# A change to a kernel

A Trainium2 kernel in Tile. Each change is traced through the code before it is run; then its result is given, and at the end why.

## The inputs

From the reference program:

~~~python
D_MODEL = 1024
BATCH = 1
SEQ = 512
DEPTH = 2
MEM_LEN = 256
HEAD_DIM = 64
N_CONV_GROUPS = 6
CONV_CH = N_CONV_GROUPS * HEAD_DIM
CONV_WIDTH = 31
N_Q_HEADS = 6
N_KV_HEADS = 2
SWA_Q = N_Q_HEADS * HEAD_DIM
SWA_KV = N_KV_HEADS * HEAD_DIM
WINDOW = 128
BLOCK = 128
N_MEM_HEADS = 4
MEM_W = N_MEM_HEADS * HEAD_DIM
D_MIX = CONV_CH + SWA_Q + MEM_W
D_IN = 2 * CONV_CH + SWA_Q + 2 * SWA_KV + MEM_W
D_FF = 2816
ROPE_THETA = 10000.0
EPS = 1e-6
kernel_name = "hymba_style_conformer_swa_memory_macaron"
_drawn_inputs = setup_inputs
def setup_inputs(seed: int = 0) -> dict:
    key = jax.random.key(seed)
    ks = iter(jax.random.split(key, 32))
    f32 = jnp.float32
    def w(shape, fan_in):
        return jax.random.normal(next(ks), shape, f32) * (fan_in ** -0.5)
    def gain(shape):
        return 1.0 + 0.02 * jax.random.normal(next(ks), shape, f32)
    def bias(shape):
        return 0.02 * jax.random.normal(next(ks), shape, f32)
    L = DEPTH
    x = jax.random.normal(next(ks), (BATCH, SEQ, D_MODEL), f32)
    mem = jax.random.normal(next(ks), (BATCH, MEM_LEN, D_MODEL), f32)
    positions = jnp.broadcast_to(jnp.arange(SEQ, dtype=jnp.int32)[None, :], (BATCH, SEQ))
    return {
        "x": x,
        "mem": mem,
        "positions": positions,
        "ffn1_norm": gain((L, D_MODEL)),
        "ffn1_w1": w((L, D_MODEL, D_FF), D_MODEL),
        "ffn1_w3": w((L, D_MODEL, D_FF), D_MODEL),
        "ffn1_w2": w((L, D_FF, D_MODEL), D_FF),
        "mix_norm": gain((L, D_MODEL)),
        "w_in": w((L, D_MODEL, D_IN), D_MODEL),
        "conv_w": w((L, CONV_WIDTH, CONV_CH), CONV_WIDTH),
        "conv_b": bias((L, CONV_CH)),
        "conv_ln_g": gain((L, CONV_CH)),
        "conv_ln_b": bias((L, CONV_CH)),
        "swa_q_norm": gain((L, HEAD_DIM)),
        "swa_k_norm": gain((L, HEAD_DIM)),
        "swa_sinks": jax.random.normal(next(ks), (L, N_Q_HEADS), f32),
        "mem_norm": gain((L, D_MODEL)),
        "w_mem_kv": w((L, D_MODEL, 2 * MEM_W), D_MODEL),
        "mem_q_norm": gain((L, HEAD_DIM)),
        "mem_k_norm": gain((L, HEAD_DIM)),
        "w_out": w((L, D_MIX, D_MODEL), D_MIX),
        "ffn2_norm": gain((L, D_MODEL)),
        "ffn2_w1": w((L, D_MODEL, D_FF), D_MODEL),
        "ffn2_w3": w((L, D_MODEL, D_FF), D_MODEL),
        "ffn2_w2": w((L, D_FF, D_MODEL), D_FF),
        "final_norm": gain((L, D_MODEL)),
    }
def setup_inputs(seed=0):
    import zlib
    import numpy as np
    out = dict(_drawn_inputs(seed))
    spreads = {}
    factors = {'ffn1_norm': 4.298,
     'mix_norm': 4.484,
     'conv_ln_g': 4.572,
     'conv_ln_b': 5.1,
     'swa_q_norm': 8.0,
     'swa_k_norm': 8.0,
     'swa_sinks': 27.8,
     'mem_norm': 8.0,
     'mem_q_norm': 8.0,
     'mem_k_norm': 8.0,
     'ffn2_norm': 5.182,
     'conv_b': 2.765}
    for name, (base, spread) in spreads.items():
        noise = np.random.default_rng([zlib.crc32(name.encode()), seed]).standard_normal(out[name].shape)
        drawn = base * np.exp(spread * noise) if base else spread * noise
        out[name] = __import__('jax').numpy.asarray(drawn.astype(out[name].dtype))
    for name, factor in factors.items():
        out[name] = (out[name] * factor).astype(out[name].dtype)
    return out
~~~

## The kernel

This version passes the check below. Parts that the changes do not touch are left out, as marked.

~~~python
import math
from contextlib import ExitStack, nullcontext
import numpy as np
import concourse.bass as bass
import concourse.tile as tile
from concourse import mybir
from concourse._compat import with_exitstack
F32 = mybir.dt.float32
F32R = mybir.dt.float32r
I32 = mybir.dt.int32
AF = mybir.ActivationFunctionType
ALU = mybir.AluOpType
AX = mybir.AxisListType
ALL = slice(None)
P = 128
D = 1024
S = 512
L = 2
MEM = 256
KD = D // P
NT = S // P
FF = 2816
NF = FF // P
QUARTERS = ((0, 6), (6, 6), (12, 6), (18, 4))
CC = 3
TAPS = 31
PAD = TAPS - 1
CCH = 384
NH = 6
NM = 4
HD = 64
EPS = 1e-6
NEG = -1e30
HEADS = (0, 3, 1, 4, 2, 5)
N_FFN1, N_MIX, N_FFN2, N_FIN, N_MEM = range(5)
UNIT = 1024
NC_SMALL = CC * TAPS + 3 * CC
ROW = 4 * HD + NH
PI2 = 2.0 * math.pi
MAGIC = 12582912.0
ORDER = "c00 c01 c10 c11 q0 q1 q2 q3 Q0 c20 Q1 c21 Q2 v0 v1 Q3 g0 V1 v2 v3 a t s"
ALONE = 13
EARLY = 59
LATER = (1, 3, 3, 3, 1, 2, 2, 1, 1, 2)
def cut(v, bits):
    m, e = math.frexp(v)
    return math.ldexp(math.floor(m * 2**bits), e - bits)
def parts(v):
    a = cut(v, 12)
    b = cut(v - a, 12)
    return a, b, float(np.float32(v - a - b))
@with_exitstack
def trunk(ctx: ExitStack, tc: tile.TileContext, xT, memT, pos, w1a, w3a, w2a, w1b, w3b, w2b,
          wconv, wqk, wvm, wmem, wout, gains, small, rows, consts, out):
    nc = tc.nc
    V, G, A, T = nc.vector, nc.gpsimd, nc.scalar, nc.tensor
    const = ctx.enter_context(tc.tile_pool(name="const", bufs=1))
    res = ctx.enter_context(tc.tile_pool(name="res", bufs=1))
    wst = ctx.enter_context(tc.tile_pool(name="wst", bufs=4))
    gp = ctx.enter_context(tc.tile_pool(name="gp", bufs=4))
    tmp = ctx.enter_context(tc.tile_pool(name="tmp", bufs=4))
    sml = ctx.enter_context(tc.tile_pool(name="sml", bufs=4))
    ps_mm = ctx.enter_context(tc.tile_pool(name="ps_mm", bufs=3, space=bass.MemoryType.PSUM))
    ps_ax = ctx.enter_context(tc.tile_pool(name="ps_ax", bufs=2, space=bass.MemoryType.PSUM))
    turn, tail, hold = [0], [None], {}
    def queued():
        return tc.issue_after(tail[0].ins)
    def mm():
        turn[0] += 1
        return bank([P, S], "mm" if turn[0] % 4 else "cf")
    def bank(shape, tag):
        if tag == "mm":
            return ps_mm.tile(shape, F32, tag=tag, name=tag)
        return ps_ax.tile(shape, F32, tag=tag, name=tag, bufs=1 if tag == "cf" else 2)
    def tm(name, tag="t", bufs=None):
        return tmp.tile([P, S], F32, tag=tag, name=name, **({"bufs": bufs} if bufs else {}))
    def sm(n, name, tag="s", bufs=9):
        return sml.tile([P, 8], F32, tag=tag, name=name, bufs=bufs)[:, 0:n]
    def raw_tile(src, cols):
        raw = wst.tile([P, UNIT], F32, tag="raw", name="raw", bufs=3)
        nc.sync.dma_start(raw[:, 0:cols], src)
        return raw
    h = res.tile([P, KD, S], F32, name="h")
    gn = const.tile([P, L, 5, KD], F32, name="gn")
    nc.sync.dma_start(gn, gains)
    first = []
    for w in (w1a, w3a):
        first.append(wst.tile([P, UNIT], F32, tag="raw", name="raw", bufs=3))
# ... lines 89 to 95 left out
    cst = const.tile([P, P + 256 + 32], F32, name="cst")
# ... lines 97 to 100 left out
    par = const.tile([P, L, NC_SMALL], F32, name="par")
    nc.sync.dma_start(par, small)
    rw = const.tile([P, L, ROW], F32, name="rw")
    nc.sync.dma_start(rw, rows)
    posi = const.tile([P, NT], I32, name="posi")
    nc.sync.dma_start(posi, pos)
    onesq = const.tile([P, P], F32, name="onesq")
    V.memset(onesq, 1.0)
    nhalf = const.tile([P, 8], F32, name="nhalf")
    V.memset(nhalf, -0.5)
    ypad = const.tile([P, CC, PAD + S], F32, name="ypad")
    G.memset(ypad[:, :, 0:PAD], 0.0)
    onec = onesq[:, 0:1]
    A.activation(sm(1, "silu"), onec, AF.Silu)
    nsink = const.tile([P, L, NH], F32, name="nsink")
    V.tensor_scalar(out=nsink, in0=rw[:, :, 4 * HD : 4 * HD + NH], scalar1=-1.0, scalar2=None, op0=ALU.mult)
    def split(hi, lo, x, on):
        a = A.activation(hi, x, AF.Copy)
        return a, on.tensor_tensor(out=lo, in0=x, in1=hi.bitcast(F32), op=ALU.subtract)
    def split_by_dma(hi, lo, x, src):
        A.activation(hi, x, AF.Copy)
        A.activation(lo, x, AF.Copy, scale=-1.0)
        G.dma_start(lo, src, accum_op=ALU.add)
    def split_scaled(hi, lo, x, col):
        a = A.activation(hi, x, AF.Copy, scale=col)
        V.scalar_tensor_tensor(out=lo, in0=x, scalar=col, in1=hi.bitcast(F32), op0=ALU.mult, op1=ALU.subtract)
        return a
    def pair():
        return (wst.tile([P, UNIT], F32R, tag="whi", name="whi"), wst.tile([P, UNIT], F32R, tag="wlo", name="wlo"))
    def weights(src, cols, on, own=None):
        hi, lo = own or pair()
        if first:
            raw = first.pop(0)
            for c in halves:
                split(hi[:, c], lo[:, c], raw[:, c], V)
            return hi, lo
        raw = raw_tile(src, cols)
        if on is G:
            split_by_dma(hi[:, 0:cols], lo[:, 0:cols], raw[:, 0:cols], src)
        else:
            split(hi[:, 0:cols], lo[:, 0:cols], raw[:, 0:cols], on)
        return hi, lo
    def mm3(ps, a, b, first, last, **more):
        T.matmul(ps, a[0], b[0], start=first, stop=False, **more)
        T.matmul(ps, a[0], b[1], start=False, stop=False, **more)
        tail[0] = T.matmul(ps, a[1], b[0], start=False, stop=last, **more)
    def at(p, *idx):
        return tuple(x[idx] for x in p)
    def blk(k, n=P):
        return slice(k * n, (k + 1) * n)
    def project(ps, w, x, ks=range(KD)):
        for k in ks:
            mm3(ps, at(w, ALL, blk(k)), at(x, ALL, k, ALL), k == 0, k == KD - 1)
    def rsq(v, n, r=None):
        r = sm(n, f"rsq{n}") if r is None else r
        rsq.at = G.tensor_tensor(out=r, in0=v, in1=nhalf[:, 0:n], op=ALU.pow)
        return r
    def col_sums(st, tag="cf"):
        ss = bank([P, 4], tag)
        for i, x in enumerate(st.sums):
            for t in range(st.n // P):
                tail[0] = T.matmul(ss[:, t : t + 1], x[:, blk(t)], onec, start=i == t == 0, stop=i == len(st.sums) - 1, skip_group_check=True)
        return ss
    def rms_cols(st, width, tag="cf", out=None):
        ss, n = col_sums(st, tag), st.n // P
        v = sm(n, f"ms{n}")
        st.ms = V.tensor_scalar(out=v, in0=ss[:, 0:n], scalar1=1.0 / width, scalar2=EPS, op0=ALU.mult, op1=ALU.add)
        return rsq(v, n, out)
    def spread(r):
        pr = bank([P, S], "pt")
        for t in range(NT):
            tail[0] = T.matmul(pr[:, blk(t)], r[:, t : t + 1].to_broadcast([P, P]), ident, start=True, stop=True)
        return pr
    def kept(pr, tag, on=A):
        R = res.tile([P, S], F32, tag=tag, name=tag)
        if on is A:
            kept.at = A.activation(R, pr, AF.Copy)
        else:
            on.tensor_copy(R, pr)
        return R
    class Stat:
        def __init__(self, tag, n=S, on=None):
            self.sums, self.tag, self.n, self.on = [], tag, n, on
        def square(self, out, src, scale):
            if self.on:
                return self.on.tensor_tensor(out=out, in0=src, in1=src, op=ALU.mult)
            return A.activation(out, src, AF.Square, scale=scale)
        def add(self, src, scale=1.0, last=False):
            if not self.sums:
                self.sums.append(res.tile([P, S], F32, tag=self.tag, name=self.tag)[:, 0 : self.n])
                self.at = self.square(self.sums[0], src, scale)
                return
            sq = tm("sq", "sq", 2)[:, 0 : self.n]
            self.at = self.square(sq, src, scale)
            if last:
                self.sums.append(sq)
            else:
                V.tensor_tensor(out=self.sums[0], in0=self.sums[0], in1=sq, op=ALU.add)
    def operand():
        return (res.tile([P, KD, S], F32R, tag="xhi", name="xhi"), res.tile([P, KD, S], F32R, tag="xlo", name="xlo"))
    class Next:
        def __init__(self, gain, *stats):
            self.x, self.gain, self.stats = operand(), gain, stats
        def __call__(self, d):
            self.at = split_scaled(self.x[0][:, d, :], self.x[1][:, d, :], h[:, d, :], self.gain[:, d : d + 1])
            for s, scale in self.stats:
                s.add(h[:, d, :], 1.0 if scale is None else scale[:, d : d + 1])
    QW = 512
    QT = 256
    PLAIN = 4
    def normed(gain, R):
        n = [gp.tile([P, 2, S], F32, tag=("ghi", "glo")[i % 2], name="n") for i in range(KD // 2)]
        for k in range(KD):
            V.scalar_tensor_tensor(out=n[k // 2][:, k % 2], in0=h[:, k, :], scalar=gain[:, k : k + 1], in1=R, op0=ALU.mult, op1=ALU.mult)
        return n
    class Seven:
        def __init__(self, n):
            self.n = n
            self.m = {}
        def quarter(self, half, i, t):
            return self.n[2 * half + i][:, :, blk(t, QT)]
        def first(self):
            near = (res.tile([P, 3, 4, QT], F32R, tag="nsh", name="mh"), res.tile([P, 3, 4, QT], F32R, tag="nsl", name="ml"))
            for i, j in enumerate((1, 2, 6)):
                self.m[j] = at(near, ALL, i)
            self.plain(1, 0, 0)
            self.plain(2, 1, 0)
            f = self.sum((0, 1), (1, 1), ALU.subtract)
            self.sum(f, (0, 0), ALU.subtract, f)
            self.cut(6, f)
        def sum(self, a, b, op, out=None):
            out = tmp.tile([P, UNIT], F32, tag="g", name="msum", bufs=2) if out is None else out
            for i in range(2):
                z = out[:, blk(i, 512)].rearrange("p (k t) -> p k t", k=2)
                V.tensor_tensor(out=z, in0=self.quarter(a[0], i, a[1]) if isinstance(a, tuple) else z, in1=self.quarter(b[0], i, b[1]), op=op)
            return out
        def plain(self, j, half, t):
            for i in range(2):
                hi, lo = at(self.m[j], ALL, blk(i, 2))
                split(hi, lo, self.quarter(half, i, t), V)
        def cut(self, j, f):
            hi, lo = (x.rearrange("p k t -> p (k t)") for x in self.m[j])
            split(hi, lo, f, V)
        def rest(self):
            far = tuple(x.rearrange("p k (u t) -> p (k u) t", t=QT) for x in operand())
            for i, j in enumerate((3, 5, 7, 4)):
                self.m[j] = at(far, ALL, blk(i, 4))
            self.plain(3, 1, 1)
            self.cut(5, self.sum((0, 0), (0, 1), ALU.subtract))
            f = self.sum((1, 1), (0, 1), ALU.subtract)
            self.cut(7, f)
            self.sum(f, (0, 0), ALU.add, f)
            self.sum(f, (1, 0), ALU.subtract, f)
            self.cut(4, f)
    def gated_pair():
        return (gp.tile([P, 2, S], F32R, tag="ghi", name="ghi"), gp.tile([P, 2, S], F32R, tag="glo", name="glo"))
    def gated():
        p = gated_pair()
        return [at(p, ALL, i, ALL) for i in range(2)]
    def unit(x):
        p = pair()
        split(p[0], p[1], x, V)
        return p
    def up_pair(l, w13, f, M):
        raw = [raw_tile(w13[i][l, f], D) for i in range(2)]
        X = []
        for i in range(2):
            x = wst.tile([P, UNIT], F32, tag="aux", name="wsum", bufs=3)
# ... lines 269 to 271 left out
        z = wst.tile([P, UNIT], F32, tag="raw", name="raw", bufs=3)
# ... lines 273 to 276 left out
        x0, x1 = blk(0, QT), blk(1, QT)
        def product(ps, w, half, j, first=False):
            for k in range(4):
                mm3(ps, at(w, ALL, blk(4 * half + k)), at(M.m[j], ALL, k), first and k == 0, k == 3, skip_group_check=True)
        u, g = (tmp.tile([P, 2, S], F32, tag=t, name=t, bufs=n) for t, n in (("u", 1), ("g", 2)))
        part = [tm("part", "sq", 2) for _ in range(2)]
        to = (u, g)
        def add(out, a, b):
            V.tensor_tensor(out=out, in0=a, in1=b, op=ALU.add)
        for i in range(2):
            w = unit(raw[i])
            product(xy[i][:, x0], w, 0, 1, first=True)
            product(xy[i][:, x1], w, 1, 2)
            A.activation(part[i], xy[i], AF.Copy)
# ... lines 291 to 293 left out
        for i in range(2):
            w = unit(raw[i])
            product(xy[i][:, x0], w, 0, 6)
            A.activation(part[i][:, x1], xy[i][:, x0], AF.Copy)
            product(zv[i][:, x0], w, 1, 3, first=True)
        for i in range(2):
            w = unit(X[i])
# ... lines 301 to 308 left out
        out = gated()
        for n, sign in enumerate((1.0, -1.0)):
            A.activation(u[:, n], u[:, n], AF.Silu, scale=sign)
        M.gated = V.tensor_tensor(out=g, in0=g, in1=u, op=ALU.mult)
        for n, sign in enumerate((1.0, -1.0)):
            hi, lo = out[n]
            A.activation(hi, g[:, n], AF.Copy, scale=sign)
            V.scalar_tensor_tensor(out=lo, in0=g[:, n], scalar=sign, in1=hi.bitcast(F32), op0=ALU.mult, op1=ALU.subtract)
        return out
    def ffn(l, w13, w2, x, sums, factors, last, at_product, aside=None, closing=None):
        def up(f, i):
            ps = bank([P, S], "po" if 2 * f + i in (3, 4) else "mm")
            with ExitStack() as held:
                for o in hold.get(2 * f + i, ()):
                    held.enter_context(tc.issue_after(o.ins))
                w = weights(w13[i][l, f], 1024, V if f == 0 or f < 3 and l == 0 and w13[0] is w1a else G)
            project(ps, w, x)
            return ps
        def gate(pp, R, u, g, hi, lo):
            V.tensor_tensor(out=u, in0=pp[0], in1=R, op=ALU.mult)
            A.activation(u, u, AF.Silu)
            V.tensor_tensor(out=g, in0=pp[1], in1=R, op=ALU.mult)
            V.tensor_tensor(out=g, in0=g, in1=u, op=ALU.mult)
            split(hi, lo, g, V)
        g, products = {}, []
        for f in range(0, PLAIN, 2):
            g[f], g[f + 1] = gated()
        if first:
            w = [weights(None, 1024, V) for _ in range(2)]
            products = [bank([P, S], "mm") for _ in range(2)]
            for k in range(KD):
                for i in range(2):
                    mm3(products[i], at(w[i], ALL, blk(k)), at(x, ALL, k, ALL), k == 0, k == KD - 1)
        while len(products) < at_product:
            products.append(up(len(products) // 2, len(products) % 2))
        with queued():
            r = sums()
        with queued():
            products.append(up(at_product // 2, at_product % 2))
        with queued():
            gain, R, after = factors(r)
        M = Seven(normed(gain, R))
        with queued():
            for f in range(0, PLAIN, 2):
                u, v = (tmp.tile([P, 2, S], F32, tag=t, name=t, bufs=n) for t, n in (("u", 1), ("g", 2)))
                for j in range(2):
                    while len(products) < 2 * (f + j) + 2:
                        products.append(up(len(products) // 2, len(products) % 2))
                    gate(products[2 * (f + j) :], R, u[:, j], v[:, j], *g[f + j])
                if not f:
                    M.first()
        M.rest()
        hold.clear()
        for q, (f0, nf) in enumerate(QUARTERS):
            ahead = 2 if q + 1 < len(QUARTERS) else 0
            for f in range(f0, f0 + nf + ahead, 2):
                if f not in g:
                    g[f], g[f + 1] = up_pair(l, w13, f, M)
                    if f == PLAIN:
# ... lines 368 to 370 left out
            def begin(d):
                w = weights(w2[l, d, :, f0 * P : (f0 + nf) * P], nf * P, V)
                ps = bank([P, S], "mm")
                for j in range(nf - 2):
                    mm3(ps, at(w, ALL, blk(j)), g[f0 + j], j == 0, False)
                begun.append((ps, w))
            for d in range(KD if ahead or not closing else KD - 2):
                while len(begun) < (d + 1 if ahead or d else 3):
                    with nullcontext() if ahead or d else queued():
                        begin(len(begun))
                ps, w = begun[d]
                for j in range(nf - 2, nf):
                    mm3(ps, at(w, ALL, blk(j)), g[f0 + j], False, j == nf - 1)
                if not q and rescale:
                    with tc.issue_after((added if d else M.gated).ins):
                        rescale(d)
# ... lines 387 to 394 left out
    cs = const.tile([P, NT, 32], F32, name="cs")
    sn = const.tile([P, NT, 32], F32, name="sn")
    def rope_tables():
        n = [P, NT, 32]
        w1, w2 = (ypad[:, c, PAD:] for c in range(2))
        a, a1, a0, k, r, q, z, ang = (x[:, blk(i)].rearrange("p (t e) -> p t e", t=NT) for x in (w1, w2) for i in range(4))
        def rnd(dst, src, mul):
            V.tensor_scalar(out=dst, in0=src, scalar1=mul, scalar2=MAGIC, op0=ALU.mult, op1=ALU.add)
            V.tensor_scalar(out=dst, in0=dst, scalar1=-MAGIC, scalar2=None, op0=ALU.add)
        def mad(dst, x, c, y):
            V.scalar_tensor_tensor(out=dst, in0=x, scalar=c, in1=y, op0=ALU.mult, op1=ALU.add)
# ... lines 406 to 408 left out
        C = parts(PI2)
# ... lines 410 to 416 left out
        for x, unit in ((a0, 4096.0), (a1, 4096.0 * 1024.0)):
            Q = parts(math.fmod(unit, PI2))
# ... lines 419 to 426 left out
        def fold(dst, shift):
            V.tensor_scalar(out=dst, in0=r, scalar1=shift, scalar2=None, op0=ALU.add)
            rnd(k, dst, 1.0 / PI2)
            for c in C:
                mad(dst, k, -c, dst)
            V.tensor_scalar(out=dst, in0=dst, scalar1=3.1415925, scalar2=-3.1415925, op0=ALU.min, op1=ALU.max)
# ... lines 433 to 436 left out
    mT = res.tile([P, 2, MEM], F32, name="mT")
    mvn = res.tile([P, 2, NM, HD + 1], F32, name="mvn")
    G.memset(mvn[:, :, :, HD : HD + 1], 1.0)
    maskr = res.tile([P, P + 256], F32R, name="maskr")
# ... lines 441 to 443 left out
    rmem = const.tile([P, 2], F32, name="rmem")
    def heads(x):
        return x.rearrange("p (h e) -> p h e", e=HD)
    def head_scale(ps, col, n, out=None):
        sq = tm("hsq", "sq", 2)[:, 0 : n * HD]
        A.activation(sq, ps, AF.Square, scale=col)
        ss, v = sm(n, f"hs{n}"), sm(n, f"hv{n}")
        V.tensor_reduce(out=ss, in_=heads(sq), axis=AX.X, op=ALU.add)
        V.tensor_scalar(out=v, in0=ss, scalar1=1.0 / HD, scalar2=EPS, op0=ALU.mult, op1=ALU.add)
        if out is None:
            return rsq(v, n)
        G.tensor_tensor(out=out, in0=v, in1=nhalf[:, 0:n], op=ALU.pow)
    def per_head(x, r, n):
        V.tensor_tensor(out=heads(x), in0=heads(x), in1=r.unsqueeze(2).to_broadcast([P, n, HD]), op=ALU.mult)
    def row(l, i):
        return rw[:, l, i * HD : (i + 1) * HD]
    cg = res.tile([P, NT, 2, 2, 32], F32, name="cg")
    sg = res.tile([P, NT, 2, 2, 32], F32, name="sg")
    gmem = const.tile([P, HD], F32, name="gmem")
    def tables(l):
        n = [P, NT, 2, 32]
        for i in range(2):
            g = row(l, i).rearrange("p (s e) -> p s e", s=2)
            V.tensor_tensor(out=cg[:, :, i], in0=cs.unsqueeze(2).to_broadcast(n), in1=g.unsqueeze(1).to_broadcast(n), op=ALU.mult)
            for half, sign in ((0, -1.0), (1, 1.0)):
                V.scalar_tensor_tensor(out=sg[:, :, i, half], in0=sn, scalar=sign,
                                       in1=g[:, 1 - half : 2 - half, :].to_broadcast([P, NT, 32]), op0=ALU.mult, op1=ALU.mult)
        V.tensor_tensor(out=gmem, in0=row(l, 2), in1=row(l, 3), op=ALU.mult)
    def to_columns(dst, src, n, tag="pt"):
        pt = bank([P, n, P], tag)
        for c in range(n):
            tail[0] = T.transpose(pt[:, c, :], src[:, blk(c)], ident)
        if dst is not None:
            A.activation(dst, pt[:, 0 : dst.shape[1], :], AF.Copy)
        return pt
    def memory(l):
        st = Stat("st", MEM) if l == 0 else None
# ... lines 481 to 497 left out
            V.tensor_copy(rmem, rms_cols(st, D, "mm"))
# ... lines 499 to 506 left out
    def prepare(l, after):
        with tc.issue_after(after.ins):
            if l == 0:
                rope_tables()
            tables(l)
        memory(l)
    def mixer(l, x, st, last):
        o = CC * TAPS
        conv_w = par[:, l, 0:o].rearrange("p (c j) -> p c j", c=CC)
        conv_b, ln_g, ln_b = (par[:, l, o + i * CC : o + (i + 1) * CC] for i in range(3))
        sink = rw[:, l, 4 * HD : 4 * HD + NH]
        here = res.tile([P, 3 * 1024], F32, tag="nsh", name="here")
        there = res.tile([P, 3 * 1024], F32, tag="nsl", name="there")
        qT = here[:, 0:1536].rearrange("p (c s) -> p c s", c=CC)
        kT = here[:, 1536:2048]
        vn = here[:, 2048 : 2048 + NT * 2 * (HD + 1)].rearrange("p (t i e) -> p t i e", t=NT, i=2)
        qmT = there[:, 0:1024].rearrange("p (i s) -> p i s", i=2)
        cv = there[:, 1024:2560].rearrange("p (c s) -> p c s", c=CC)
        G.memset(vn[:, :, :, HD : HD + 1], 1.0)
        scratch = [wst.tile([P, UNIT], F32, tag="aux", name=f"aux{i}", bufs=3) for i in range(3)]
        uu = tmp.tile([P, 2, S], F32, tag="u", name="uu", bufs=1)
        query = [tmp.tile([P, 2, S], F32, tag="g", name="query", bufs=2) for _ in range(2)]
        third = tm("pr", "pr", 1)
        rings = {"pr": [uu[:, 0], uu[:, 1], third], "ptb": [scratch[0][:, blk(i, S)] for i in range(2)],
                 "yn": [scratch[1][:, blk(i, CCH)] for i in range(2)], "cv": [scratch[2][:, blk(i, S)] for i in range(2)]}
        def ring(name):
            r = rings[name]
            r.append(r.pop(0))
            return r[-1]
        R, rc = None, const.tile([P, NT], F32, tag="rc", name="rc")
        ww = {}
        def spare():
            return tuple(z.rearrange("p i s -> p (i s)") for z in gated_pair())
        biased, raised, ended, turning = {}, {}, [], []
        def conv_half(c, i):
            nonlocal R
            ps = mm()
            with tc.issue_after((opened[0] if c == 2 else st.ms if i else st.at).ins) if c else nullcontext():
                w = weights(wconv[l, c, i], 1024, V if c < 2 else G)
            if (c, i) == (0, 1):
                with queued():
                    project(ps, w, x, range(5))
                with queued():
                    R = kept(spread(rc), "R", V)
                with queued():
                    project(ps, w, x, range(5, KD))
            else:
                with queued():
                    project(ps, w, x)
            if c == i == 0:
                with queued():
                    rms_cols(st, D, out=rc)
            halves.append((c, i, ps))
            while halves and R is not None:
                gate(*halves.pop(0))
        halves, opened = [], []
        def gate(c, i, ps):
            u = ypad[:, c, PAD:]
            if not i:
                V.tensor_tensor(out=u, in0=ps, in1=R, op=ALU.mult)
                return
            s = ring("cv")
            V.tensor_tensor(out=s, in0=ps, in1=R, op=ALU.mult)
            opened.append(A.activation(s, s, AF.Sigmoid))
            V.tensor_tensor(out=u, in0=u, in1=s, op=ALU.mult)
        rq = const.tile([P, NT, 8], F32, tag="rq", name="rq")
        rm = const.tile([P, NT, NM], F32, tag="rm", name="rm")
        def queries(t):
            if not t:
                ww["q"] = []
                for i in range(4):
                    with tc.issue_after((opened[0] if i == 3 else st.ms).ins):
                        ww["q"].append(weights(wqk[l, i], 1024, V if i < 2 else G, spare()))
            ps = mm()
            with queued():
                for k in range(KD):
                    mm3(ps, at(x, ALL, k, blk(t)), at(ww["q"][k // 2], ALL, blk(k % 2, 512)), k == 0, k == KD - 1)
            q, q2 = query[t // 2][:, t % 2], uu[:, t % 2]
            A.activation(q, ps, AF.Copy, scale=rc[:, t : t + 1])
            head_scale(ps, rc[:, t : t + 1], 8, rq[:, t, :])
            qv, q2v = (z.rearrange("p (h s e) -> p h s e", s=2, e=32) for z in (q, q2))
            for i, (h0, n) in enumerate(((0, NH), (NH, 2))):
                for half in range(2):
                    G.tensor_tensor(out=q2v[:, h0 : h0 + n, half, :], in0=qv[:, h0 : h0 + n, 1 - half, :],
                                    in1=sg[:, t, i, half].unsqueeze(1).to_broadcast([P, n, 32]), op=ALU.mult)
            for i, (h0, n) in enumerate(((0, NH), (NH, 2))):
                z = heads(q)[:, h0 : h0 + n, :]
                V.tensor_tensor(out=z, in0=z, in1=cg[:, t, i].rearrange("p s e -> p (s e)").unsqueeze(1).to_broadcast([P, n, HD]),
                                op=ALU.mult)
            V.tensor_tensor(out=q, in0=q, in1=q2, op=ALU.add)
            per_head(q[:, CCH:], rq[:, t, NH:], 2)
        keyed = []
        def query_columns(t):
            with queued():
                pt = to_columns(qT[:, :, blk(t)], query[t // 2][:, t % 2], 4)
            keyed.append(A.activation(kT[:, blk(t)], pt[:, CC, :], AF.Copy, scale=HD**-0.5))
        def memory_query(t):
            return (scratch[0] if t < 2 else query[0][:, 0])[:, blk(t % 2, 256)]
# ... lines 605 to 617 left out
        def value_columns(t):
            with queued():
                to_columns(qmT[:, :, blk(t)], memory_query(t), 2)
        yy, y, sunk = [], [], []
        nmw, esw = (const.tile([P, NT, 2, CC], F32, tag=t, name=t) for t in ("nmw", "esw"))
        nmr = const.tile([P, NT, 2, 2], F32, tag="nmr", name="nmr")
        by_half = lambda z: z.rearrange("p (c i) -> p i c", i=2)
        sinks, nsinks = by_half(sink), by_half(nsink[:, l, :])
        def scored(kind, pairs):
            n = len(pairs)
            b, c = pairs[0]
            W = P if kind == "w" and not b else 2 * P
# ... lines 630 to 664 left out
        def powers(kind, b, c, scores, W):
            pr = ring("pr").rearrange("p (i k) -> p i k", i=2)
            nm, rr = (nmw, rq) if kind == "w" else (nmr, rm)
            for i in range(2):
                n = 2 * c + i
                raised[kind, b, c] = A.activation(pr[:, i, 0:W], scores[i], AF.Exp, bias=nm[:, b, i, c : c + 1], scale=rr[:, b, n : n + 1])
            return pr
        def turned(pr, W):
            nk = W // P
            pt = bank([P, 2, 2, P], "pt")
            with queued():
                for i in range(2):
                    for j in range(nk):
                        tail[0] = T.transpose(pt[:, i, j, :], pr[:, i, blk(j)], ident)
            ptb = ring("ptb").rearrange("p (i j q) -> p i j q", i=2, j=2)
            A.activation(ptb[:, :, 0:nk, :], pt[:, :, 0:nk, :], AF.Copy)
            return ptb, nk
        def weighted(kind, b, c, ptb, nk, po):
            with queued():
                for i in range(2):
                    for j in range(nk):
                        v = vn[:, b - nk + 1 + j, i, :] if kind == "w" else mvn[:, j, 2 * c + i, :]
                        tail[0] = T.matmul(po[:, 2 * c + i, :], ptb[:, i, j, :], v, start=(j == 0), stop=(j == nk - 1))
        def scaled(kind, b, po):
            n = NH if kind == "w" else NM
            rd = sm(n, f"rd{n}", "a", 4)
# ... lines 691 to 699 left out
            return z
        def attended(kind, b, z, tag="pt"):
            n = CC if kind == "w" else 2
            pt = bank([P, n, P], tag)
# ... lines 704 to 713 left out
        GROUPS = (("r", (0, 0), (0, 1)), ("r", (1, 0), (1, 1)), ("w", (0, 0), (0, 1), (0, 2)), ("w", (1, 0), (1, 1)), ("w", (2, 0), (2, 1)),
                  ("w", (1, 2), (2, 2)), ("r", (2, 0), (2, 1)), ("r", (3, 0), (3, 1)), ("w", (3, 0), (3, 1)), ("w", (3, 2)))
        begun = {}
        def begin(n):
            begun[n] = scored(GROUPS[n][0], GROUPS[n][1:])
        def attention():
# ... lines 720 to 723 left out
            def close():
                nonlocal late
                if late is None:
                    return
                kind, b, c, *x = late
                late = None
                if (kind, b) not in po:
                    po[kind, b] = bank([P, NH if kind == "w" else NM, HD + 1], "po")
                weighted(kind, b, c, *x, po[kind, b])
                left[kind, b] -= 1
                if not left[kind, b]:
                    done.append((kind, b, scaled(kind, b, po[kind, b])))
            for d in range(4):
                with tc.issue_after(keyed[2].ins):
                    out_weights(d)
            for tag in ("xhi", "xlo"):
                staged.append(res.tile([P, KD * S], F32, tag=tag, name="raw"))
            for d in range(4, KD):
                nc.sync.dma_start(staged[0][:, blk(d - 4, 640)], wout[l, d, :, CCH:])
            for d in range(KD):
                nc.sync.dma_start(staged[1][:, blk(d, CCH)], wout[l, d, :, 0:CCH])
            yy.extend([gated_pair() for _ in range(KD // 2)][::-1])
            y.extend(at(p, ALL, i, ALL) for p in yy for i in range(2))
            for n, (kind, *pairs) in enumerate(GROUPS):
                ready = list(done)
                done.clear()
                final = n + 1 == len(GROUPS)
                for z, (b, c) in enumerate(pairs):
                    pr = powers(kind, b, c, [ps[:, z, :] for ps in begun[n][0]], begun[n][1])
                    if z == len(pairs) - 1 and n + 2 < len(GROUPS):
                        begin(n + 2)
                    x = turned(pr, begun[n][1])
                    if final:
                        while ready:
                            attended(*ready.pop(0), "mm")
                    close()
                    late = (kind, b, c, *x)
                    if n in (1, 2) and not z:
                        value_columns(n + 1)
                for r in ready:
                    attended(*r, "mm" if n + 2 == len(GROUPS) else "pt")
            close()
            out_rows(0, MEMORY)
            out_rows(1, MEMORY)
            for r in done:
                attended(*r)
            out_rows(2, MEMORY)
            for d in range(4):
                out_rows(d, (*MEMORY, *OWN) if d > 2 else OWN)
                out_weights(d + 4)
            out_rows(4, (*MEMORY, *OWN))
        OWN, MEMORY = range(CC), range(CC, 5)
        oo, out_w, staged, summed, later = [], [], [], [], []
        def out_weights(d):
            if d < 4:
                out_w.append(weights(wout[l, d, :, CCH:], 640, G))
                return
            out_w.append(at(pair(), ALL, slice(0, 640)))
            later.append(split(*out_w[d], staged[0][:, blk(d - 4, 640)], V)[0])
        def out_rows(d, rows):
            if d == len(oo):
                oo.append(bank([P, S], ("mm", "mm", "mm", "po", "po", "cf", "pt", "pt")[d]))
            with queued():
                for n in rows:
                    mm3(oo[d], at(out_w[d], ALL, blk(n)), y[CC + n], n == CC, False)
        def tap(c, j):
            if not j:
                V.tensor_scalar(out=cv[:, c, :], in0=ypad[:, c, 0:S], scalar1=conv_w[:, c, 0:1], scalar2=conv_b[:, c : c + 1],
                                op0=ALU.mult, op1=ALU.add)
                return
            V.scalar_tensor_tensor(out=cv[:, c, :], in0=ypad[:, c, j : j + S], scalar=conv_w[:, c, j : j + 1],
                                   in1=cv[:, c, :], op0=ALU.mult, op1=ALU.add)
        def taps():
            turns = [(c, j) for c in (0,) for j in range(ALONE)]
# ... lines 798 to 801 left out
            turns += [(2, j) for j in range(ALONE, TAPS)]
            for n, (c, j) in enumerate(turns):
                n -= EARLY
                group = sum(n >= sum(LATER[:g]) for g in range(1, len(LATER) + 1))
                m = n - sum(LATER)
                behind = biased[group] if m < 0 else (ended[-2], turning[-4][1], *[ended[-1]] * 3)[m] if m < 5 else turning[-1][1]
                with tc.issue_after(behind.ins) if n >= 0 else nullcontext():
                    tap(c, j)
        swished = []
        def swish():
            s1 = ring("cv")
            with tc.issue_after(sunk[-1].ins):
                G.tensor_tensor(out=s1, in0=cv[:, 0, :], in1=cv[:, 1, :], op=ALU.add)
            summed.append(G.tensor_tensor(out=s1, in0=s1, in1=cv[:, 2, :], op=ALU.add))
            pm = bank([P, S], "pt")
            with queued():
                tail[0] = T.matmul(pm, onesq, s1, start=True, stop=True)
            st = Stat("st")
            for c in range(CC):
                V.scalar_tensor_tensor(out=cv[:, c, :], in0=pm, scalar=-1.0 / CCH, in1=cv[:, c, :], op0=ALU.mult, op1=ALU.add)
                st.add(cv[:, c, :], last=c == CC - 1)
            out_rows(5, (*MEMORY, *OWN))
            with queued():
                r = rms_cols(st, CCH, "pt")
            with tc.issue_after(st.at.ins):
                A.activation(sm(1, "silu"), onec, AF.Silu)
            out_rows(6, MEMORY)
            with queued():
                RL = kept(spread(r), "RL")
            out_rows(6, OWN)
            for c in range(CC):
                s = third if c == 2 else ring("cv")
                V.tensor_tensor(out=s, in0=cv[:, c, :], in1=RL, op=ALU.mult)
                A.activation(s, s, AF.Silu, scale=ln_g[:, c : c + 1], bias=ln_b[:, c : c + 1])
                swished.append(split(y[c][0], y[c][1], s, V))
            hold.update({i: swished[2] for i in range(3)})
            out_rows(7, (*MEMORY, *OWN))
        for step in ORDER.split():
            f = {"c": conv_half, "q": queries, "Q": query_columns, "v": values, "V": value_columns, "g": begin, "a": attention,
                 "t": taps, "s": swish}[step[0]]
            f(*map(int, step[1:]))
        more = res.tile([P, 4, 2 * CCH], F32R, tag="nsh", name="whi")
        ours = [[tmp.tile([P, UNIT], F32R, tag="g", name="whi", bufs=2)[:, 0 : 2 * CCH] for _ in range(2)],
                [wst.tile([P, UNIT], F32R, tag="aux", name="whi", bufs=3)[:, 0 : 2 * CCH] for _ in range(2)],
                [more[:, 0], more[:, 1]], [more[:, 2], more[:, 3]]]
        for i, own in enumerate(ours):
            raw = staged[1][:, blk(i, 2 * CCH)]
            with tc.issue_after((later[1] if i > 1 else turning[-1][0]).ins):
                A.activation(own[0], raw, AF.Copy)
                A.activation(own[1], raw, AF.Copy, scale=-1.0)
            with tc.issue_after((rsq.at if i > 1 else summed[0]).ins):
                for j in range(2):
                    G.dma_start(own[1][:, blk(j, CCH)], wout[l, 2 * i + j, :, 0:CCH], accum_op=ALU.add)
        for d in range(KD):
            w = at(ours[d // 2], ALL, blk(d % 2, CCH))
            with queued():
                for n in range(CC):
                    mm3(oo[d], at(w, ALL, blk(n)), y[n], False, n == CC - 1)
            V.tensor_tensor(out=h[:, d, :], in0=oo[d], in1=h[:, d, :], op=ALU.add)
            last(d)
            if d == KD - 1:
                hold[3] = (nxt.stats[0][0].at,)
    st = Stat("st")
    nxt = Next(gn[:, 0, N_FFN1])
    for d in range(KD):
        nxt(d)
        st.add(h[:, d, :], last=d == KD - 1)
    def stages(st, gain):
        def factors(r):
            return gain, kept(spread(r), "R"), lambda: None
        return lambda: rms_cols(st, D), factors
    for l in range(L):
        x, new = nxt.x, Stat("st")
        nxt = None
        def into(gain, *stats):
            def last(d):
                nonlocal nxt
                if d == 0:
                    nxt = Next(gain, *stats)
                nxt(d)
            return last
        if l == 0:
            sums, factors = stages(st, gn[:, l, N_FFN1])
        st = new
        ffn(l, (w1a, w3a), w2a, x, sums, factors, into(gn[:, l, N_MIX], (st, None)), 2, lambda after: prepare(l, after))
        before, st = st, Stat("st")
        mixer(l, nxt.x, before, into(gn[:, l, N_FFN2], (st, None)))
        sums, factors = stages(st, gn[:, l, N_FFN2])
        st, fin = Stat("st"), gn[:, l, N_FIN]
        if l + 1 < L:
            st2 = Stat("RL")
            gg = const.tile([P, KD], F32, name="gg")
            V.tensor_tensor(out=gg, in0=fin, in1=gn[:, l + 1, N_FFN1, :], op=ALU.mult)
            ffn(l, (w1b, w3b), w2b, nxt.x, sums, factors, into(gg, (st, None), (st2, fin)), 1)
            def sums(st=st, st2=st2):
                rf = rms_cols(st, D)
                ss = col_sums(st2)
                v, r2 = sm(NT, "v2"), sm(NT, "r2")
                V.tensor_tensor(out=v, in0=rf, in1=rf, op=ALU.mult)
                V.tensor_tensor(out=v, in0=ss, in1=v, op=ALU.mult)
                V.tensor_scalar(out=v, in0=v, scalar1=1.0 / D, scalar2=EPS, op0=ALU.mult, op1=ALU.add)
                V.tensor_tensor(out=r2, in0=rsq(v, NT), in1=rf, op=ALU.mult)
                return rf, r2
            def factors(r, gg=gg, fin=fin):
                R = kept(spread(r[1]), "R")
                def after():
                    RF = kept(spread(r[0]), "RL")
                    return lambda d: V.scalar_tensor_tensor(out=h[:, d, :], in0=h[:, d, :], scalar=fin[:, d : d + 1], in1=RF,
                                                            op0=ALU.mult, op1=ALU.mult)
                return gg, R, after
        else:
            def closing(l, f0, nf, g, w):
                half = [blk(i, QT) for i in range(2)]
                kept_sq, ss = {}, {}
                def products(d, i):
                    ps = bank([P, S], "po" if i == 0 else "mm")[:, 0:QT]
                    with queued():
                        for j in range(nf):
                            mm3(ps, at(w[d - 6], ALL, blk(j)), at(g[f0 + j], ALL, half[i]), j == 0, j == nf - 1)
                    z = h[:, d, half[i]]
                    done = V.scalar_tensor_tensor(out=z, in0=ps, scalar=0.5, in1=z, op0=ALU.mult, op1=ALU.add)
                    sq = tm("sq", "sq", 2)[:, 0:QT]
                    A.activation(sq, z, AF.Square)
                    if d < KD - 1:
                        V.tensor_tensor(out=st.sums[0][:, half[i]], in0=st.sums[0][:, half[i]], in1=sq, op=ALU.add)
                    else:
                        kept_sq[i] = sq
                    return done
                def columns(i):
                    ss[i] = bank([P, 4], "cf")
                    with queued():
                        for n, x in enumerate((st.sums[0][:, half[i]], kept_sq[i])):
                            for t in range(QT // P):
                                tail[0] = T.matmul(ss[i][:, t : t + 1], x[:, blk(t)], onec, start=n == t == 0, stop=n == 1,
                                                   skip_group_check=True)
                    v = sm(QT // P, "msh")
                    mean = V.tensor_scalar(out=v, in0=ss[i][:, 0 : QT // P], scalar1=1.0 / D, scalar2=EPS, op0=ALU.mult, op1=ALU.add)
                    return rsq(v, QT // P), mean
                def spread_half(r):
                    pr = bank([P, QT], "pt")
                    with queued():
                        for t in range(QT // P):
                            tail[0] = T.matmul(pr[:, blk(t)], r[:, t : t + 1].to_broadcast([P, P]), ident, start=True, stop=True)
                    return pr
                def scaling(i, pr, ds):
                    for d in ds:
                        z = h[:, d, half[i]]
                        V.scalar_tensor_tensor(out=z, in0=z, scalar=fin[:, d : d + 1], in1=pr, op0=ALU.mult, op1=ALU.mult)
                        if d % 2:
                            nc.sync.dma_start(out[:, d - 1 : d + 1, half[i]], h[:, d - 1 : d + 1, half[i]])
# ... lines 952 to 980 left out
    def rows2(m):
        n = m.shape[-1]
        return m.reshape(L, 4, 2, P, n).transpose(0, 1, 3, 2, 4).reshape(L, 4, P, 2 * n)
# ... lines 984 to 1002 left out
def kernel(**inputs):
    import concourse.bacc as bacc
    from concourse.bass_utils import run_bass_kernel_spmd
    nc = bacc.Bacc("TRN2", target_bir_lowering=False, num_devices=1)
    laid = _laid_out(inputs)
    args = {n: nc.dram_tensor(f"in_{n}", a.shape, mybir.dt.from_np(a.dtype), kind="ExternalInput").ap() for n, a in laid.items()}
    out = nc.dram_tensor("out_0", (P, KD, S), F32, kind="ExternalOutput").ap()
    with tile.TileContext(nc, schedule_with_timeline_sim=True) as tc:
        trunk(tc, out=out, **args)
    r = run_bass_kernel_spmd(nc, [{f"in_{n}": a for n, a in laid.items()}], core_ids=[0])
    got = r.results[0]["out_0"]
    return np.ascontiguousarray(got.transpose(2, 1, 0)).reshape(1, S, D)
~~~

## The check

Each version is built for the chip and then run in the instruction-level simulator with its race detector on. The run must end, and the outputs must be finite and agree with the reference within bounds. A version can fail by a data race, a semaphore race, a deadlock, NaN or inf, wrong values, a read of memory that it has not written, or a refusal by the build. The simulator fills memory that was never written with NaN and refuses most reads of bytes that still belong to an earlier tile. Tile gives a tile its slot at its first write; tiles of one tag take their slots in the order in which the code first writes them, while other ready work may be reordered; a deadlock over slots is found when the kernel is built.

## Change 1, to the kernel above

~~~diff
--- before.py
+++ after.py
@@ -161,8 +161,20 @@
             for t in range(st.n // P):
                 tail[0] = T.matmul(ss[:, t : t + 1], x[:, blk(t)], onec, start=i == t == 0, stop=i == len(st.sums) - 1, skip_group_check=True)
         return ss
-    def rms_cols(st, width, tag="cf", out=None):
-        ss, n = col_sums(st, tag), st.n // P
+    def pieces(st, tag="cf"):
+        ss = []
+        def piece(t):
+            def go():
+                if not ss:
+                    ss.append(bank([P, 4], tag))
+                with queued():
+                    for i, x in enumerate(st.sums):
+                        tail[0] = T.matmul(ss[0][:, t : t + 1], x[:, blk(t)], onec, start=i == t == 0, stop=i == len(st.sums) - 1,
+                                           skip_group_check=True)
+            return go
+        return ss, [piece(t) for t in range(st.n // P)]
+    def rms_cols(st, width, tag="cf", out=None, ss=None):
+        ss, n = col_sums(st, tag) if ss is None else ss[0], st.n // P
         v = sm(n, f"ms{n}")
         st.ms = V.tensor_scalar(out=v, in0=ss[:, 0:n], scalar1=1.0 / width, scalar2=EPS, op0=ALU.mult, op1=ALU.add)
         return rsq(v, n, out)
@@ -316,13 +328,20 @@
             V.scalar_tensor_tensor(out=lo, in0=g[:, n], scalar=sign, in1=hi.bitcast(F32), op0=ALU.mult, op1=ALU.subtract)
         return out
     def ffn(l, w13, w2, x, sums, factors, last, at_product, aside=None, closing=None):
-        def up(f, i):
+        def up(f, i, among=()):
             ps = bank([P, S], "po" if 2 * f + i in (3, 4) else "mm")
             with ExitStack() as held:
                 for o in hold.get(2 * f + i, ()):
                     held.enter_context(tc.issue_after(o.ins))
                 w = weights(w13[i][l, f], 1024, V if f == 0 or f < 3 and l == 0 and w13[0] is w1a else G)
-            project(ps, w, x)
+            if not among:
+                project(ps, w, x)
+                return ps
+            for k in range(KD):
+                with queued():
+                    project(ps, w, x, [k])
+                for go in among[2 * k : 2 * k + 2]:
+                    go()
             return ps
         def gate(pp, R, u, g, hi, lo):
             V.tensor_tensor(out=u, in0=pp[0], in1=R, op=ALU.mult)
@@ -341,10 +360,9 @@
                     mm3(products[i], at(w[i], ALL, blk(k)), at(x, ALL, k, ALL), k == 0, k == KD - 1)
         while len(products) < at_product:
             products.append(up(len(products) // 2, len(products) % 2))
-        with queued():
-            r = sums()
-        with queued():
-            products.append(up(at_product // 2, at_product % 2))
+        among, sums = sums()
+        products.append(up(at_product // 2, at_product % 2, among))
+        r = sums()
         with queued():
             gain, R, after = factors(r)
         M = Seven(normed(gain, R))
@@ -544,18 +562,22 @@
             with tc.issue_after((opened[0] if c == 2 else st.ms if i else st.at).ins) if c else nullcontext():
                 w = weights(wconv[l, c, i], 1024, V if c < 2 else G)
             if (c, i) == (0, 1):
+                ss, among = pieces(st)
+                for k in range(2):
+                    with queued():
+                        project(ps, w, x, [k])
+                    for go in among[2 * k : 2 * k + 2]:
+                        go()
+                rms_cols(st, D, out=rc, ss=ss)
                 with queued():
-                    project(ps, w, x, range(5))
+                    project(ps, w, x, range(2, 6))
                 with queued():
                     R = kept(spread(rc), "R", V)
                 with queued():
-                    project(ps, w, x, range(5, KD))
+                    project(ps, w, x, range(6, KD))
             else:
                 with queued():
                     project(ps, w, x)
-            if c == i == 0:
-                with queued():
-                    rms_cols(st, D, out=rc)
             halves.append((c, i, ps))
             while halves and R is not None:
                 gate(*halves.pop(0))
@@ -771,7 +793,7 @@
             for d in range(4):
                 out_rows(d, (*MEMORY, *OWN) if d > 2 else OWN)
                 out_weights(d + 4)
-            out_rows(4, (*MEMORY, *OWN))
+            out_rows(4, (*MEMORY, OWN[0]))
         OWN, MEMORY = range(CC), range(CC, 5)
         oo, out_w, staged, summed, later = [], [], [], [], []
         def out_weights(d):
@@ -782,7 +804,7 @@
             later.append(split(*out_w[d], staged[0][:, blk(d - 4, 640)], V)[0])
         def out_rows(d, rows):
             if d == len(oo):
-                oo.append(bank([P, S], ("mm", "mm", "mm", "po", "po", "cf", "pt", "pt")[d]))
+                oo.append(bank([P, S], ("mm", "mm", "mm", "po", "po", "pt", "pt", "cf")[d]))
             with queued():
                 for n in rows:
                     mm3(oo[d], at(out_w[d], ALL, blk(n)), y[CC + n], n == CC, False)
@@ -813,16 +835,20 @@
             with tc.issue_after(sunk[-1].ins):
                 G.tensor_tensor(out=s1, in0=cv[:, 0, :], in1=cv[:, 1, :], op=ALU.add)
             summed.append(G.tensor_tensor(out=s1, in0=s1, in1=cv[:, 2, :], op=ALU.add))
-            pm = bank([P, S], "pt")
+            pm = bank([P, S], "cf")
             with queued():
                 tail[0] = T.matmul(pm, onesq, s1, start=True, stop=True)
             st = Stat("st")
             for c in range(CC):
                 V.scalar_tensor_tensor(out=cv[:, c, :], in0=pm, scalar=-1.0 / CCH, in1=cv[:, c, :], op0=ALU.mult, op1=ALU.add)
-                st.add(cv[:, c, :], last=c == CC - 1)
-            out_rows(5, (*MEMORY, *OWN))
-            with queued():
-                r = rms_cols(st, CCH, "pt")
+                st.add(cv[:, c, :])
+            out_rows(4, OWN[1:])
+            ss, among = pieces(st)
+            for rows, at_ in (((*MEMORY, *OWN[:2]), among[:2]), (OWN[2:], among[2:])):
+                out_rows(5, rows)
+                for go in at_:
+                    go()
+            r = rms_cols(st, CCH, ss=ss)
             with tc.issue_after(st.at.ins):
                 A.activation(sm(1, "silu"), onec, AF.Silu)
             out_rows(6, MEMORY)
@@ -852,11 +878,12 @@
             with tc.issue_after((rsq.at if i > 1 else summed[0]).ins):
                 for j in range(2):
                     G.dma_start(own[1][:, blk(j, CCH)], wout[l, 2 * i + j, :, 0:CCH], accum_op=ALU.add)
-        for d in range(KD):
-            w = at(ours[d // 2], ALL, blk(d % 2, CCH))
+        near = ((0, 0), (1, 0), (2, 0), (0, 1), (0, 2), (1, 1), (1, 2), (2, 1), (2, 2))
+        for d, n in (*near, *((d, n) for d in range(3, KD) for n in range(CC))):
             with queued():
-                for n in range(CC):
-                    mm3(oo[d], at(w, ALL, blk(n)), y[n], False, n == CC - 1)
+                mm3(oo[d], at(ours[d // 2], ALL, slice(d % 2 * CCH + n * P, d % 2 * CCH + n * P + P)), y[n], False, n == CC - 1)
+            if n < CC - 1:
+                continue
             V.tensor_tensor(out=h[:, d, :], in0=oo[d], in1=h[:, d, :], op=ALU.add)
             last(d)
             if d == KD - 1:
@@ -865,11 +892,14 @@
     nxt = Next(gn[:, 0, N_FFN1])
     for d in range(KD):
         nxt(d)
-        st.add(h[:, d, :], last=d == KD - 1)
+        st.add(h[:, d, :])
     def stages(st, gain):
         def factors(r):
             return gain, kept(spread(r), "R"), lambda: None
-        return lambda: rms_cols(st, D), factors
+        def sums():
+            ss, among = pieces(st)
+            return among, lambda: rms_cols(st, D, ss=ss)
+        return sums, factors
     for l in range(L):
         x, new = nxt.x, Stat("st")
         nxt = None
@@ -894,8 +924,10 @@
             V.tensor_tensor(out=gg, in0=fin, in1=gn[:, l + 1, N_FFN1, :], op=ALU.mult)
             ffn(l, (w1b, w3b), w2b, nxt.x, sums, factors, into(gg, (st, None), (st2, fin)), 1)
             def sums(st=st, st2=st2):
-                rf = rms_cols(st, D)
-                ss = col_sums(st2)
+                (s1, a1), (s2, a2) = pieces(st), pieces(st2, "pt")
+                return a1 + a2, lambda: both(st, s1, s2)
+            def both(st, s1, s2):
+                rf, ss = rms_cols(st, D, ss=s1), s2[0]
                 v, r2 = sm(NT, "v2"), sm(NT, "r2")
                 V.tensor_tensor(out=v, in0=rf, in1=rf, op=ALU.mult)
                 V.tensor_tensor(out=v, in0=ss, in1=v, op=ALU.mult)
~~~

### Trace

1. The diff, in order.
- `pieces` replaces one block of column sums with four closures per Stat. Each writes one column of a `[P, 4]` bank, tag "cf" by default. `rms_cols` accepts that bank as `ss`.
- `up` takes `among` and runs up to two closures after each k of the projection.
- `ffn` unpacks `among, sums = sums()`, then calls `up`, then `sums()`.
- `conv_half` moves the sums from the end of (0,0) into (0,1), after k = 0 and k = 1.
- `attention` stops `out_rows(4, ...)` at `OWN[0]`.
- `out_rows` tags for d = 5, 6, 7 go from cf, pt, pt to pt, pt, cf.
- `swish`: `pm` goes from pt to cf. The last square is added into `sums[0]`. `out_rows(4, OWN[1:])` is added, and the sums go between the rows of d = 5 in a cf bank.
- The final loop over (d, n) is reordered for d < 3.
- `stages` and the layer-boundary `sums` return closures. The second Stat's bank has tag pt.

2. Column sums one column at a time. For t = 0 the first matmul has `start=i == t == 0`, true once. Columns 1 to 3 have start False. By the Trainium skill's page on PSUM, the starting matmul clears the written bits of the whole bank on the quadrants it covers, so later columns find clear bits and overwrite. Each Stat now ends with one entry in `sums`, since no printed call passes `last=True`, so each column takes one matmul. The matmuls between them go to other banks and do not touch those bits. The values come out as before.

3. Are all columns written before `rms_cols` reads `ss[:, 0:n]`? In `conv_half`, k = 0 runs `among[0:2]` and k = 1 runs `among[2:4]`: four columns. In `up`, k = 0..3 runs eight closures at the layer boundary; with four closures, k = 0 and 1 suffice. In `swish` the tuples run `among[:2]` and `among[2:]`. In `ffn`, every bank exists by the time `ss[0]` or `s2[0]` is taken, because `sums()` is called after `up`. No unwritten column is read.

4. New names. `among, sums = sums()` rebinds a parameter after calling it. `OWN[0]` indexes a range and gives an int. `OWN[1:]` is range(1, 3), so `out_rows(4, ...)` completes d = 4 with n = 1, 2; its start flag `n == CC` stays only on the first memory row. `both` reads `rf` from bank cf and `ss` from bank pt. These are sound.

5. Final loop. `near` visits d = 0, 1, 2 with n = 0, 1, 2 each exactly once, and n = 2 comes last for each d. The slice for d = 1, n = 2 is 384 + 256 = 640 to 768, inside 768 columns. Stop is set at n = 2, and the add into `h` follows only then, through `if n < CC - 1: continue`. Banks `oo[0..2]` are separate. This closes.

6. Bank budget. `ps_mm` has 3 slots for mm. `bank` gives `bufs=1 if tag == "cf" else 2`, so cf has 1, pt 2, po 2: eight in all. Nothing in the diff adds slots. The question is whether the new tags fit the lifetimes in `swish`.

7. `swish`, run by hand for tags cf and pt.
- `pm = bank([P, S], "cf")`: one cf slot, written by the ones matmul, read by three vector ops, then released.
- `pieces(st)` takes cf at its first closure; that bank is written after `pm`'s readers, because the squares depend on `cv`, which those readers write. So cf is free by then.
- `out_rows(5, ...)`: `len(oo)` is 5, since d = 0..4 were opened in `attention`. `oo[5]` is a pt tile: slot A.
- `rms_cols(st, CCH, ss=ss)` reads cf; `r` follows from it.
- `out_rows(6, MEMORY)`: `len(oo)` is 6, so `oo[6]` is opened, again pt: slot B, provided the attention's pt tiles have drained. Its first write is `mm3(oo[6], ...)` with n = 3.
- `RL = kept(spread(r), "RL")`: `spread` begins with `pr = bank([P, S], "pt")`. This is a third pt tile.

8. Can slot A or B come free for `pr`? `oo[5]` and `oo[6]` are read only by `V.tensor_tensor(out=h[:, d, :], in0=oo[d], ...)` in the final loop. That add for d = 5 or 6 follows `mm3(oo[d], ..., y[n], ...)` for n = 0..2. `y[0..2]` is written in `swish` by `split(y[c][0], y[c][1], s, V)`, and `s` comes from `in1=RL`. `RL` is the copy of `pr`. So `pr` needs a slot from `oo[5]` or `oo[6]`, whose last use needs `pr`: a closed circle.

9. Could `pr` take its slot before `oo[6]`? Tiles of one tag are first written in code order, and `out_rows(6, MEMORY)` stands before `spread(r)`. Moreover, even in another order, `oo[6]` would merely wait; but the code order and the queued chain, in which `spread`'s matmuls are traced after that block's `tail[0]`, leave `oo[6]` first. Does any other line shorten the lifetime? `out_rows(6, OWN)` only accumulates further into the same bank. Nothing printed releases it.

10. Comparison with the former tags as a count check. There `oo[5]` was cf, `oo[6]` took one pt slot, `pr` took the other and was released after the copy into `RL`, and `oo[7]` then took it. At the moment of `spread` two pt tiles were live. Now it is three against two. `pm` and the sums left pt, but both are short-lived and already gone at that point, so the move frees nothing there.

11. A second place: bank cf in `conv_half`. `mm()` hands out cf on every fourth call. At (0,1) `ps` is taken first, and the sums then need cf; if that call were the fourth, `ps` would hold cf until `gate`, which needs `R` from those sums. The count depends on calls in hidden parts (values, scored). This stays open, and the forecast does not need it.

12. Layer boundary: the second bank has tag pt. Two pt slots exist, and `spread` follows after `both` has read it, so three tiles are never needed at once on the printed lines.

13. Weighing. The arithmetic, indices and written-bit handling hold. The pt tag in `swish` needs three banks at once with two available, and the wait for the third depends on itself. This holds on every schedule and in the first layer, and it is met when slots are assigned during the build. Nothing in the diff adds slots or makes a tile larger, so it is not a space refusal; it is a cycle over slots. The cf question in step 11 would have the same form. The forecast is a deadlock.

Verdict before the run: it deadlocks (chance of passing: 3 in 100).

### Result

The version deadlocked.

~~~text
DeadlockException: Deadlock detected!
Tile raw_5415 (needed by I-5416, InstDMACopy from kernel.py::81) is waiting for a slot of tag 'raw' (without tag= or offset=, a tile's tag is its name) of pool 'wst' (bufs=3); all of that tag's slots are held by raw_5285, raw_5316, raw_5383.
Tile wsum_5635 (needed by I-5636, InstDMACopy from kernel.py::281) is waiting for a slot of tag 'aux' of pool 'wst' (bufs=3); all of that tag's slots are held by aux2_3744, whi_5137, whi_5138.
Tile pt_5090 (needed by I-5091, InstMatmult from kernel.py::184) is waiting for a slot of tag 'pt' (without tag= or offset=, a tile's tag is its name) of pool 'ps_ax' (bufs=2); all of that tag's slots are held by pt_5056, pt_5083.
If the tiles on a line above must be live at the same time, raise bufs= for their tag or give some of them another tag.
  line 1042, in kernel: with tile.TileContext(nc, schedule_with_timeline_sim=True) as tc:
~~~

## Trying a fix

Steps 7 and 8 found it: `pt_5090`, wanted by I-5091 at line 184, is likely `pr`; holders `pt_5056` and `pt_5083` are likely `oo[5]` and `oo[6]`. Moving `oo[6]` to cf cures it. Step 11's cf hazard is mended with pt sums.

~~~diff
--- before.py
+++ after.py
@@ -563,5 +563,5 @@
                 w = weights(wconv[l, c, i], 1024, V if c < 2 else G)
             if (c, i) == (0, 1):
-                ss, among = pieces(st)
+                ss, among = pieces(st, "pt")
                 for k in range(2):
                     with queued():
@@ -805,5 +805,5 @@
         def out_rows(d, rows):
             if d == len(oo):
-                oo.append(bank([P, S], ("mm", "mm", "mm", "po", "po", "pt", "pt", "cf")[d]))
+                oo.append(bank([P, S], ("mm", "mm", "mm", "po", "po", "pt", "cf", "pt")[d]))
             with queued():
                 for n in rows:
~~~

In `swish`, cf serves `pm`, the sums, then `oo[6]`; pt holds `oo[5]` and `pr`, and `oo[7]` follows once `RL` is copied. No wait closes on itself. In `conv_half`, the sums and `pr` fit pt's two slots even if `ps` holds cf. No bank is added and no arithmetic changes. The remaining risk is a left-out user of cf or pt, or a second fault that the deadlock hid. Chance of passing: 86 in 100.

The patched version passed the check.

The run confirms that the slots now suffice; the patched version was not run on a chip. The "likely" can be dropped: counted from the first hunk, line 184 is the matmul in `spread`, and the six matmuls of `out_rows(6, MEMORY)` fill the numbers between `pt_5083` and `pt_5090`. Moving `oo[6]` cures the fault for the check and keeps the change, except that `oo[6]` leaves pt, so its memory rows must wait until the sums in cf have been read. The `conv_half` hunk was not run alone. "Step 11's cf hazard" overstates an open doubt: it guesses at left-out `mm()` calls, and no run shows the hazard.

## Why change 1 failed

The rule that decides is in the code, `bufs=1 if tag == "cf" else 2`, with Tile's slots filled in the order of first writes: a wait for a slot can end only if some holder's last use does not depend on the waiting tile. Before change 1, `oo[5]` was cf, so at the spread only `oo[6]` and the spread's own bank were live in pt.

On a chip. The build stops while the instructions are being ordered, so no program exists and nothing reaches a chip.

The trace in hindsight. Steps 7 and 8 decided it, and they hold. Step 2's "no printed call passes `last=True`" holds of the printed lines, but "Each Stat now ends with one entry" says more than they support: most of `memory`, which has a Stat of its own, is left out. That Stat is summed by `rms_cols(st, D, "mm")`, so through `col_sums` and not `pieces`, and the forecast does not rest on it. Step 2's "The values come out as before" holds only up to rounding: the last square is now added on VectorE, where it had a matmul of its own. Step 11's doubt about `mm()` giving cf at (0,1) is settled for the first layer: `oo[5]` had its slot there, and its rows need `rc`, which comes from those sums. For the second layer it stays open: it rests on unprinted calls, and the patched version takes those sums in pt, so its pass does not settle it.

To carry over. When a tile moves to another tag, count the tiles of that tag live at each later request. Where they fill the slots, check that at least one holder can be released without the tile that is waiting.
